# A change to a kernel

A Trainium2 kernel in raw Bass. Each change is traced through the code before it is run; then its result is given, and at the end why.

## The inputs

From the reference program:

~~~python
D_MODEL = 1024
BATCH = 1
SEQ = 1024
DEPTH = 1
GRID_W = 64
CTX_LEN = 256
EPS = 1e-6
GLA_HEADS = 4
GLA_DK = D_MODEL // 16
GLA_DV = D_MODEL // 8
GLA_QK = GLA_HEADS * GLA_DK
GLA_V = GLA_HEADS * GLA_DV
GLA_RANK = 16
GLA_TAU = 16.0
GLA_CHUNK = 16
GDN_HEADS = 4
GDN_DK = D_MODEL // 8
GDN_DV = D_MODEL // 8
GDN_QK = GDN_HEADS * GDN_DK
GDN_V = GDN_HEADS * GDN_DV
GDN_CONV_DIM = 2 * GDN_QK + GDN_V
CONV_W = 3
GDN_CHUNK = 64
D_MIX = GLA_V + GDN_V
D_FF = 4 * D_MODEL
PROJ_WIDTHS = (GLA_QK, GLA_QK, GLA_V, GLA_V, GLA_RANK, GDN_CONV_DIM, GDN_V, 2 * GDN_HEADS, 2 * GDN_HEADS)
PROJ_DIM = GLA_QK * 2 + GLA_V * 2 + GLA_RANK + GDN_CONV_DIM + GDN_V + 4 * GDN_HEADS
kernel_name = "hybrid_gla_gdn_prefix_dit"
_drawn_inputs = setup_inputs
def setup_inputs(seed: int = 0) -> dict:
    key = jax.random.key(seed)
    ks = jax.random.split(key, 20)
    f32 = jnp.float32
    def nrm(k, shape, scale):
        return jax.random.normal(k, shape, f32) * scale
    x = nrm(ks[0], (BATCH, SEQ, D_MODEL), 1.0)
    c = nrm(ks[1], (BATCH, D_MODEL), 1.0)
    ctx = nrm(ks[2], (BATCH, CTX_LEN, D_MODEL), 1.0)
    c_ctx = nrm(ks[3], (D_MODEL,), 1.0)
    w_ada = nrm(ks[4], (DEPTH, D_MODEL, 6 * D_MODEL), 0.5 * D_MODEL ** -0.5)
    b_ada = nrm(ks[5], (DEPTH, 6 * D_MODEL), 0.01)
    norm1_g = 1.0 + nrm(ks[6], (DEPTH, D_MODEL), 0.02)
    norm2_g = 1.0 + nrm(ks[7], (DEPTH, D_MODEL), 0.02)
    w_in = nrm(ks[8], (DEPTH, D_MODEL, PROJ_DIM), D_MODEL ** -0.5)
    gla_w_lr = nrm(ks[9], (DEPTH, 2, GLA_RANK, GLA_QK), GLA_RANK ** -0.5)
    gla_b_lr = nrm(ks[10], (DEPTH, 2, GLA_QK), 0.1)
    gdn_conv_w = nrm(ks[11], (DEPTH, CONV_W, GDN_CONV_DIM), CONV_W ** -0.5)
    gdn_a_log = jnp.log(jax.random.uniform(ks[12], (DEPTH, 2, GDN_HEADS), f32, 1.0, 16.0))
    dt = jnp.exp(jax.random.uniform(ks[13], (DEPTH, 2, GDN_HEADS), f32, math.log(1e-3), math.log(1e-1)))
    gdn_dt_bias = dt + jnp.log(-jnp.expm1(-dt))
    gla_norm_g = 1.0 + nrm(ks[14], (DEPTH, GLA_DV), 0.02)
    gdn_norm_g = 1.0 + nrm(ks[15], (DEPTH, GDN_DV), 0.02)
    w_out = nrm(ks[16], (DEPTH, D_MIX, D_MODEL), D_MIX ** -0.5)
    w_ff1 = nrm(ks[17], (DEPTH, D_MODEL, D_FF), D_MODEL ** -0.5)
    w_ff2 = nrm(ks[18], (DEPTH, D_FF, D_MODEL), D_FF ** -0.5)
    final_norm_g = 1.0 + nrm(ks[19], (D_MODEL,), 0.02)
    return {"x": x, "c": c, "ctx": ctx, "c_ctx": c_ctx, "w_ada": w_ada, "b_ada": b_ada,
            "norm1_g": norm1_g, "norm2_g": norm2_g, "w_in": w_in, "gla_w_lr": gla_w_lr,
            "gla_b_lr": gla_b_lr, "gdn_conv_w": gdn_conv_w, "gdn_a_log": gdn_a_log,
            "gdn_dt_bias": gdn_dt_bias, "gla_norm_g": gla_norm_g, "gdn_norm_g": gdn_norm_g,
            "w_out": w_out, "w_ff1": w_ff1, "w_ff2": w_ff2, "final_norm_g": final_norm_g}
def setup_inputs(seed=0):
    import zlib
    import numpy as np
    out = dict(_drawn_inputs(seed))
    spreads = {}
    factors = {'ctx': 3.652,
     'c_ctx': 5.712,
     'b_ada': 3.335,
     'norm1_g': 7.681,
     'norm2_g': 19.709,
     'gla_b_lr': 8.0,
     'gla_norm_g': 29.598,
     'gdn_norm_g': 29.979,
     'final_norm_g': 8.16}
    for name, (base, spread) in spreads.items():
        noise = np.random.default_rng([zlib.crc32(name.encode()), seed]).standard_normal(out[name].shape)
        drawn = base * np.exp(spread * noise) if base else spread * noise
        out[name] = __import__('jax').numpy.asarray(drawn.astype(out[name].dtype))
    for name, factor in factors.items():
        out[name] = (out[name] * factor).astype(out[name].dtype)
    return out
~~~

## The kernel

This version passes the check below. Parts that the changes do not touch are left out, as marked.

~~~python
from contextlib import ExitStack
import numpy as np
import concourse.bass as bass
from concourse import mybir
F32 = mybir.dt.float32
F32R = mybir.dt.float32r
ALU = mybir.AluOpType
ACT = mybir.ActivationFunctionType
AX = mybir.AxisListType
P = 128
D = 1024
KT = D // P
NLAT, NCTX = 1024, 256
NTOK = NLAT + NCTX
TL, TC = NLAT // P, NCTX // P
NT = TL + TC
# ... lines 17 to 33 left out
class Alloc:
# ... lines 35 to 40 left out
    def sem(self, name):
        if not self.sems:
            self.ctx.callback(self.clear_sems)
        self.sems.append(self.nc.alloc_semaphore(name=self.tag + name))
        return self.sems[-1]
# ... lines 46 to 56 left out
def modulate_phase(nc, A, K, S):
    with ExitStack() as ctx:
# ... lines 59 to 85 left out
        cols_ready, cols_done, sel_done = m.sem("cols_ready"), m.sem("cols_done"), m.sem("sel2_done")
# ... lines 87 to 89 left out
        mod_done, sc1_done = m.sem("mod_done"), m.sem("sc1_done")
        hf_act, hf_dve, hi_done, lo_done = m.sem("hf_act"), m.sem("hf_dve"), m.sem("hi_done"), m.sem("lo_done")
        small_hi = m.sem("small_hi")
        both = (ps_mod, ps_cols)
# ... lines 94 to 112 left out
        def _(sp):
            sp.dma_start(craw[:, 0, :], A["c"].rearrange("a (p k) -> p (a k)", k=KT)).then_inc(ld_c, 16)
            sp.dma_start(craw[:, 1, :], A["c_ctx"].rearrange("(p k) -> p k", k=KT)).then_inc(ld_c, 16)
# ... lines 116 to 120 left out
            sp.dma_start(K.sel[:], A["k_sel"]).then_inc(ld_sel, 16)
# ... lines 122 to 146 left out
        def _(act):
            act.wait_ge(ld_c, 32)
            act.wait_ge(pad_done, 1)
            act.activation(K.csil[:, :, 0:2].rearrange("p k v -> p v k"), craw[:], ACT.Silu).then_inc(c_silu, 1)
# ... lines 151 to 163 left out
            def turned(t):
# ... lines 165 to 223 left out
        def _(dve):
            dve.memset(K.csil[:], 0.0).then_inc(pad_done, 1)
            def variance(r):
# ... lines 227 to 229 left out
                dve.tensor_scalar(var[:, q], ss[:, q], 1.0 / D, EPS, ALU.mult, ALU.add).then_inc(var_done, 1)
            def diagonal(r):
# ... lines 232 to 235 left out
                for t in range(t0, t0 + n):
                    if t >= 4:
                        dve.wait_ge(t_ready, 2 * (t - 3))
                    dve.tensor_scalar(diag[:, t % 4], K.ident[:], rstd[:, t:t + 1], None, ALU.mult).then_inc(diag_done, 1)
            def turned(t):
# ... lines 241 to 244 left out
            def scales(g):
# ... lines 246 to 250 left out
                dve.tensor_tensor(K.mod[:, 0:16].rearrange("p (z k) v -> p z k v", z=2)[:, :, ks],
                                  both[g % 2][:, 8 * g:8 * g + 4 * n].rearrange("p (z j v) -> p z j v", z=2, j=n),
                                  K.cols[:, 0:16].rearrange("p (z k) -> p z k", z=2)[:, :, ks].unsqueeze(3).broadcast_to([P, 2, n, 2]),
                                  ALU.add).then_inc(mod_done, 1)
                dve.wait_ge(mod_done, g + 1)
                dve.scalar_tensor_tensor(sc1[:, ks], K.mod[:, 8 + k:8 + k + n], 1.0,
                                         K.cols[:, 48 + k:48 + k + n].unsqueeze(2).broadcast_to([P, n, 2]),
                                         ALU.add, ALU.mult).then_inc(sc1_done, 1)
# ... lines 259 to 279 left out
            dve.tensor_reduce(sel2[:], K.sel[:, 0:8].rearrange("p (n v) -> p v n", v=2), AX.X, ALU.add).then_inc(sel_done, 1)
# ... lines 281 to 289 left out
            dve.tensor_copy(K.cols[:], ps_cols[:, :100]).then_inc(cols_done, 1)
# ... lines 291 to 321 left out
        def _(pe):
# ... lines 323 to 345 left out
            def select(g):
                n = GROUPS[g][1]
                pe.wait_ge(row_done, g + 1)
                if g == 0:
                    pe.wait_ge(sel_done, 1)
                if g == 1:
                    pe.wait_ge(cols_done, 1)
                if g >= 2:
                    pe.wait_ge(mod_done, g - 1)
# ... lines 355 to 375 left out
def project_phase(nc, A, K, S):
    with ExitStack() as ctx:
        m = Alloc(nc, ctx, "proj_")
        W = 256
        UNITS = [("small", 0, 48, 0),
# ... lines 381 to 387 left out
        NU = len(UNITS)
        VA = [un[0] for un in UNITS].index("va")
        LRSEG = (2, 0, 1)
        PW = C + 1
        raw = m.sb("raw", [P, 2, KT, W])
        whi = m.sb("whi", [P, 2, KT, W], F32R)
        wlo = m.sb("wlo", [P, 2, KT, W], F32R)
        room = m.sb("room", [P, 11520])
        tok_sb = room[:, :2560].rearrange("p (x t n) -> p x t n", x=2, n=P)
        u_sb, y_sb, sq_sb = (room[:, 2560 + NTOK * i:2560 + NTOK * (i + 1)] for i in range(3))
        z_sb, n_sb = (room[:, 6400 + 2560 * i:8960 + 2560 * i].rearrange("p (x n) -> p x n", x=2) for i in range(2))
# ... lines 399 to 405 stand in the diff
        eps = m.sb("eps", [P, 1])
# ... lines 407 to 412 stand in the diff
        za = m.sb("za", [P, NT, 8])
        zb = m.sb("zb", [P, NT, 8])
        zc = m.sb("zc", [P, NT, 8])
        ps_main = m.ps("ps_main", [P, 3, 512])
        ps_sq = m.ps("ps_sq", [P, 3, 512])
# ... lines 418 to 423 left out
        ss_ready, lnss_done, rs_done, n_done = m.sem("ss_ready"), m.sem("lnss_done"), m.sem("rs_done"), m.sem("n_done")
        tr_ready, tr_out = m.sem("tr_ready"), m.sem("tr_out")
        st_n = [m.sem("st_n0"), m.sem("st_n1")]
# ... lines 427 to 433 stand in the diff
        lr_ready, lr_abs, lr_exp, lr_ln, lr_done = (m.sem(n) for n in ("lr_ready", "lr_abs", "lr_exp", "lr_ln", "lr_done"))
        ab_act, ab_dve = m.sem("ab_act"), m.sem("ab_dve")
        SEG = [(0, 512), (512, 512), (1024, 256)]
# ... lines 437 to 447 stand in the diff
        st_g = [m.sem(f"st_g{i}") for i in range(4)]
        LAST_GATE = NU - 1
        rowt = sum_m[:80].rearrange("p x d n -> p (x d n)")[:, :3 * P]
        outs = []
        for u, (kind, _, width, h0) in enumerate(UNITS):
            if kind == "small":
                for s in range(3):
                    outs.append((u, kind, 0, s))
            elif kind in ("k", "v", "q", "ka", "qa"):
# ... lines 457 to 463 left out
        for i, (u, kind, j, _) in enumerate(outs):
# ... lines 465 to 469 left out
        def n_norm(i):
            return sum(k != "v" for k in kinds[:i])
        def n_turn(i):
            return sum(k != "q" for k in kinds[:i])
# ... lines 474 to 477 left out
        CTX = 4
        KIN, QIN = LEVELS, LEVELS + 1
# ... lines 480 to 486 stand in the diff
                return 3 * j + s if kind == "ka" else 6 + 2 * j + s
            if kind in ("va", "gate"):
                return 10 + NT * (u - VA) + j if kind == "va" else 10 + 2 * NT + TL * (u - VA - 2) + j
# ... lines 490 to 496 stand in the diff
        def item(i):
            part, kind = ITEMS[i]
# ... lines 499 to 501 left out
            return t0, n, kind, slots[SLOT[i]], cs, off, z
# ... lines 503 to 509 left out
        def _(sp):
            wv = A["w_in"].rearrange("(k p) n -> p k n", p=P)
            def load_unit(u):
                kind, col, width, _ = UNITS[u]
                if u >= 3:
                    sp.wait_ge(lo_done, u - 2)
# ... lines 516 to 529 stand in the diff
            sp.dma_start(alog[:], A["gdn_a_log"].rearrange("z h -> (z h)").partition_broadcast(P)).then_inc(ld_s, 16)
            sp.dma_start(dtb[:], A["gdn_dt_bias"].rearrange("z h -> (z h)").partition_broadcast(P)).then_inc(ld_s, 16)
            def load_sums():
                sp.wait_ge(main_ready, 3)
                for x, n in enumerate(("k_tri", "k_trix", "k_chunk")):
                    sp.dma_start(sum_m[:, x], A[n]).then_inc(ld_sums, 16)
            def store_item(i):
                t0, n, kind, w, _, _, _ = item(i)
                sp.wait_ge(wt_done, i + 1)
                if kind == KIN:
                    s = pos_of(t0)
                    dst = S["kin"][s:s + n]
                elif kind == QIN:
                    dst = S["qin"][t0:t0 + n]
                else:
                    dst = S["wl"][t0:t0 + n, :, kind]
                w = w.rearrange("p (z t n) -> p z t n", z=2, t=n)
                for z in range(2):
                    sp.dma_start(dst[:, :, z].rearrange("t p a n -> p t (a n)"), w[:, z]).then_inc(st_w[SLOT[i]], 16)
            def store_gate(t):
# ... lines 550 to 586 stand in the diff
            pool.memset(eps[:], EPS).then_inc(init_done, 1)
            pool.memset(raT[:], 1.0).then_inc(init_done, 1)
            pool.memset(restart[:], 1.0).then_inc(init_done, 1)
            pool.wait_ge(init_done, 3)
            pool.memset(restart[:].rearrange("p (x n) -> p x n", n=PW)[:, :, 0], 0.0).then_inc(init_done, 1)
            def store_norm(i):
                u, j = conv_tiles[i]
                head = UNITS[u][3] + j
                n = n_norm(i)
# ... lines 596 to 618 left out
            pool.wait_ge(main_out, out_by[VA - 1])
# ... lines 620 to 622 left out
            nt = 0
            for u, (kind, _, _, h0) in enumerate(UNITS):
                if kind in ("va", "gate"):
                    for t in range(TL if kind == "gate" else NT):
# ... lines 627 to 635 left out
                        pool.dma_start(dst, t_sb[:, nt % 4]).then_inc(st_t[nt % 4], 16)
# ... lines 637 to 640 left out
            for i in range(4):
                pool.wait_ge(st_t[i], 16 * ((nt + 3 - i) // 4))
# ... lines 643 to 646 left out
        def _(act):
# ... lines 648 to 658 left out
            def finish_conv(i):
                kind = kinds[i]
                act.wait_ge(conv_done, i + 1)
                if i >= 2:
                    act.wait_ge(n_done, n_norm(i - 1))
# ... lines 664 to 668 left out
                if kind != "v":
                    act.wait_ge(z_done, i + 1)
                    if n_norm(i):
                        act.wait_ge(ss_ready, n_norm(i))
                        act.wait_ge(n_done, n_norm(i))
                    act.activation(sq_sb[:, :n], z_sb[:, i % 2, :n], ACT.Square).then_inc(sq_done, 1)
            def finish_norm(i):
# ... lines 676 to 682 left out
                act.activation(sq_sb[:, :n], ps_sq[:, :, :].rearrange("p s n -> p (s n)")[:, :n], ACT.Ln,
                               bias=eps[:]).then_inc(lnss_done, 1)
                act.wait_ge(lnss_done, k + 1)
                act.activation(sq_sb[:, :n], sq_sb[:, :n], ACT.Exp, scale=-0.5).then_inc(rs_done, 1)
            act.wait_ge(init_done, 2)
            split(1)
            nt = 0
# ... lines 690 to 695 stand in the diff
                act.activation(lr_e[:, b, :n], ps_sq[:, j % 3, :n], ACT.Abs).then_inc(lr_abs, 1)
                act.wait_ge(lr_abs, j + 1)
                act.activation(lr_e[:, b, :n], lr_e[:, b, :n], ACT.Exp, scale=-1.0).then_inc(lr_exp, 1)
                act.wait_ge(lr_exp, j + 1)
                act.activation(lr_e[:, b, :n], lr_e[:, b, :n], ACT.Ln, bias=1.0).then_inc(lr_ln, 1)
            def weight_exp(i):
                t0, n, kind, w, cs, off, z = item(i)
                log_exp()
                act.wait_ge(df_done, i + 1)
                if kind < KIN:
                    act.activation(w, w, ACT.Exp, scale=GLA_DECAY).then_inc(ex_done, 1)
                    return
                mine, half_ = (0, 1) if kind == KIN else (1, 0)
                rows = lambda x: w[:, 512 * x:512 * x + 512].rearrange("p (x n) -> p x n", n=C)
                direct = view(cs, off + (z if kind == KIN else 1), [[PW, 8], [1, C]])
                act.activation(rows(mine), rows(mine), ACT.Exp, scale=GLA_DECAY)
                act.activation(rows(half_), direct, ACT.Exp, scale=GLA_DECAY).then_inc(ex_done, 1)
            def chunk_rates(x):
# ... lines 714 to 720 left out
                for z in range(2):
                    act.activation(K.ga_a[:, s:s + 2 * n, z].rearrange("p (t c) a -> p t a c", c=2),
                                   view(cs, 4 * n * PW * z + C, [[4 * PW, n], [2 * PW, 2], [PW, 2]]),
                                   ACT.Exp, scale=GLA_DECAY).then_inc(rate_out, 1)
            for i, (u, kind, j, s) in enumerate(outs):
                act.wait_ge(main_ready, i + 1)
                if kind == "small":
# ... lines 728 to 730 left out
                    if s == 2:
                        log_exp()
                        act.wait_ge(ab_turned, 1)
                        act.activation(small[:].rearrange("p t n -> p (t n)"), ps_sq[:, 0, :NT * 16], ACT.Copy).then_inc(ab_out, 1)
# ... lines 735 to 752 left out
                elif kind in ("ka", "qa"):
                    t0, n = SEG[s]
                    if kind == "ka" and j == 0 and s == 0:
# ... lines 756 to 760 left out
                    if kind == "ka" and j == 0 and s == 0:
                        finish_norm(len(conv_tiles) - 1)
                else:
                    if u == LAST_GATE and j >= 4:
# ... lines 765 to 770 stand in the diff
                                   ACT.Silu if kind == "gate" else ACT.Copy).then_inc(main_out, 1)
                    nt += 1
                    if (u, j) == (VA, 3):
# ... lines 774 to 781 left out
                    if (u, j) == (VA + 1, 3):
                        act.wait_ge(row_ready, 1)
                        act.activation(rowt, ps_tr[:80, 1, :3 * P], ACT.Copy).then_inc(row_out, 1)
                    if (u, j) == (VA + 1, 4):
                        for x in (2, 0, 1):
                            chunk_rates(x)
# ... lines 788 to 795 stand in the diff
        def _(dve):
            step = [0]
            def then_step(ins):
                step[0] += 1
                ins.then_inc(conv_step, 1)
                dve.wait_ge(conv_step, step[0])
# ... lines 802 to 828 left out
            def norm(cn):
# ... lines 830 to 832 left out
                k = n_norm(cn)
                n = NLAT if kind == "q" else NTOK
                dve.wait_ge(rs_done, k + 1)
                if k >= 2:
                    dve.wait_ge(st_n[k % 2], stored_n(k))
                if 2 <= k < 6:
# ... lines 839 to 849 stand in the diff
                k = n_turn(cn)
                if k >= 2 and 0 in groups:
                    dve.wait_ge(st_tok[k % 2], 32 * (k // 2))
# ... lines 853 to 861 left out
            dve.tensor_tensor(za[:], small[:, :, 0:8], dtb[:].unsqueeze(1).broadcast_to([P, NT, 8]),
                              ALU.add).then_inc(ab_dve, 1)
# ... lines 864 to 877 left out
            def rates(j):
                x = LRSEG[j // 4]
                n, cs = SEG[x][1] // P, cs_of[x]
                if j == 0:
                    for b in range(2):
                        dve.wait_ge(st_n[b], 4 * 16 + 2 * 16)
                    dve.memset(view(room[:, 5120:9280], 0, [[PW, 64]]), 0.0).then_inc(pad_done, 1)
                    dve.memset(view(cs_ctx, 0, [[PW, 16]]), 0.0).then_inc(pad_done, 1)
# ... lines 886 to 894 left out
                last.then_inc(lr_done, 1)
                if j % 4 == 3:
                    dve.wait_ge(lr_done, j + 1)
                    for x in range(4 * n):
                        at = slice(2 * PW * x, 2 * PW * (x + 1))
                        last = dve.tensor_tensor_scan(cs[:, at], restart[:], cs[:, at], 0.0, ALU.mult, ALU.add)
                    last.then_inc(cs_done, 1)
            def weight_sums(i):
                t0, n, kind, w, cs, off, z = item(i)
# ... lines 904 to 909 stand in the diff
                ahead, past, half_ = off, off + z, 8 * C
                if kind >= KIN:
                    src, to = (ahead, 0) if kind == KIN else (past - 1, half_)
                    ends = ahead if kind == KIN else past
                    dve.tensor_tensor(view(w, to, [[C, 8], [1, C]]), view(cs, ends + C, [[PW, 8], [0, C]]),
# ... lines 915 to 924 left out
            def weigh(i):
                t0, n, kind, w, _, _, _ = item(i)
                dve.wait_ge(ex_done, i + 1)
                dve.wait_ge(main_out, out_by[VA - 2] if kind == KIN else out_by[VA - 1])
                w = w.rearrange("p (z t n) -> p z t n", z=2, t=n)
                if kind >= KIN:
                    by = qk[:, t0:t0 + n, 1 if kind == KIN else 0].rearrange("p t a n -> p t (a n)").unsqueeze(1).broadcast_to([P, 2, n, 2 * P])
                else:
                    by = qk[:, t0:t0 + n].rearrange("p t z a n -> p z t (a n)")
                dve.tensor_tensor(w, w, by, ALU.mult).then_inc(wt_done, 1)
            def token_scales():
# ... lines 936 to 939 left out
                dve.scalar_tensor_tensor(K.sm[:, :, :, 0], K.egc, -1.0, K.beta[:], ALU.mult, ALU.mult).then_inc(sm_dve, 1)
# ... lines 941 to 946 left out
            for i, (u, kind, j, s) in enumerate(outs):
# ... lines 948 to 953 left out
                    turn_out(cn - 2, (2,))
                if kind == "ka" and j == 0 and s == 0:
                    norm(len(conv_tiles) - 1)
                if (u, kind, j) == (VA, "va", 6):
                    token_scales()
# ... lines 959 to 988 stand in the diff
                    pe.wait_ge(ld_s, 64)
# ... lines 990 to 1001 stand in the diff
                    last = pe.transpose(ps_sq[:, 0, t * 16:(t + 1) * 16], raT[32:48, t * P:(t + 1) * P], K.ident[32:48, 32:48])
                last.then_inc(ab_turned, 1)
            def running_sums():
# ... lines 1005 to 1008 left out
                for x in range(2):
                    for d in range(2):
                        pe.matmul(ps_tr[:, 0, 80 * x + 40 * d:80 * x + 40 * d + 40], sum_m[:, x, d], la(d), start=True, stop=True)
# ... lines 1012 to 1020 left out
            def sums(cn):
# ... lines 1022 to 1025 left out
                if k:
                    pe.wait_ge(lnss_done, k)
# ... lines 1028 to 1033 left out
            def turn(cn, groups):
# ... lines 1035 to 1037 left out
                if kinds[cn] == "k":
                    pe.wait_ge(n_done, n_norm(cn) + 1)
# ... lines 1040 to 1052 left out
            for i, (u, kind, j, s) in enumerate(outs):
# ... lines 1054 to 1058 left out
                if kind == "small":
                    t0, n = SEG[s]
                    for k in range(KT):
                        last = mm3(pe, ps_main[:width, i % 3, :n], K.ws_hi[:, k], K.ws_lo[:, k],
                                   K.hhi[:, k, t0:t0 + n], K.hlo[:, k, t0:t0 + n], k == 0, k == KT - 1)
                    last.then_inc(main_ready, 1)
                elif kind in ("va", "gate"):
                    ts = slice(j * P, (j + 1) * P)
                    if (u, j) == (VA, 0):
                        running_sums()
                    if (u, j) == (VA + 1, 0):
                        turn_rows()
                    for k in range(KT):
# ... lines 1072 to 1082 stand in the diff
                    for k in range(KT):
                        last = mm3(pe, ps_main[:, i % 3, :n], whi[:, b, k, cs], wlo[:, b, k, cs],
                                   K.hhi[:, k, t0:t0 + n], K.hlo[:, k, t0:t0 + n], k == 0, k == KT - 1)
                    last.then_inc(main_ready, 1)
                    cn = conv_no.get((u, j), len(conv_tiles) if (kind, j) == ("ka", 0) else 0)
                    last_s = 1 if kind == "q" else 2
                    if kind == "k" and cn == 0 and s == 0:
                        turn_small()
                    if cn >= 1 and s == (0 if kind == "ka" else 1):
# ... lines 1092 to 1100 stand in the diff
        m = Alloc(nc, ctx, "mix_")
        R2 = range(2)
        lev_m, inc_m, str_m = m.sb("lev_m", [P, 2, LEVELS, C]), m.sb("inc_m", [P, 2, C]), m.sb("str_m", [P, 2, C])
# ... lines 1104 to 1161 left out
        bank = lambda b: b[:].rearrange("p (h j) -> p h j", h=NH)
# ... lines 1163 to 1171 left out
        def _(sp):
# ... lines 1173 to 1241 left out
            def step(p, r):
# ... lines 1243 to 1262 left out
        def _(pool):
            pool.memset(st[:], 0.0).then_inc(init_done, 1)
            def weigh(s):
                pool.wait_ge(ld_rows, 128 * (s + 1))
                if s == 0:
                    pool.wait_ge(ld_inc, 32)
                pool.tensor_tensor(bbc[:], bbc[:], str_m[:].unsqueeze(2).broadcast_to([P, 2, NH, C]),
                                   ALU.mult).then_inc(bm_done, 1)
                pool.wait_ge(bm_done, s + 1)
                pool.wait_ge(e_done, s + 1)
                pool.tensor_tensor(bbc[:], ebc[:], bbc[:], ALU.mult).then_inc(eb_done, 1)
                if lat(s):
                    pool.wait_ge(eb_done, s + 1)
                    pool.tensor_tensor(ebc[:], ebc[:], inc_m[:].unsqueeze(2).broadcast_to([P, 2, NH, C]),
                                       ALU.mult).then_inc(em_done, 1)
            def scale_queries(s):
# ... lines 1279 to 1281 left out
                pool.tensor_tensor(qc[s % 2][:], qc[s % 2][:], egb[:], ALU.mult).then_inc(qd_done, 1)
            def decay_state(s, n):
# ... lines 1284 to 1286 left out
                for d in R2:
                    pool.tensor_tensor(st[:, d], st[:, d], aB[:, part(d, n), d, pos(d, s)].unsqueeze(2).broadcast_to([P, NH, P]),
                                       ALU.mult).then_inc(sta_done[d], 1)
            weigh(0)
            def step(p, r):
# ... lines 1292 to 1301 left out
        def _(act):
# ... lines 1303 to 1354 left out
            def step(p, r):
# ... lines 1356 to 1380 left out
        def _(dve):
            def system(s):
                dve.wait_ge(eb_done, s + 1)
                for b in R2:
                    dve.wait_ge(kk_ready[b], s + 1)
                    dve.tensor_tensor(gt[:, b], cells(pd[b]), bbc[:, b], ALU.mult).then_inc(g0_done[b], 1)
                    if lat(s):
                        dve.wait_ge(em_done, s - TC + 1)
                        dve.tensor_tensor(att[s % 2][:, b], cells(pd[b], 1), ebc[:, b], ALU.mult).then_inc(at_done[b], 1)
# ... lines 1390 to 1400 left out
            def inverse(s):
                dve.wait_ge(g_ready, LEVELS * (s + 1))
                for b in R2:
                    dve.tensor_tensor(tt[:, b], eye[:].unsqueeze(1).broadcast_to([P, NH, C]), cells(pd[b], 1),
                                      ALU.add).then_inc(tt_done[b], 1)
            def scale_weight(k):
# ... lines 1407 to 1411 left out
                dve.scalar_tensor_tensor(w, w, ngain[:, k // NH:k // NH + 1], gt1[:], ALU.mult, ALU.mult).then_inc(wo_scaled, 1)
            def residual(s, n):
                dve.wait_ge(ks_ready, 2 * s + n + 1)
                dve.wait_ge(bv_done, s + 1)
                for h in range(NH):
                    dve.scalar_tensor_tensor(rr[:, h], pr[0][:, head(h)], smn[:, n, s, 0, h:h + 1], vtn[:, n, h],
                                             ALU.mult, ALU.add).then_inc(r_done, 1)
            def state(s, n):
                dve.wait_ge(ds_ready, 2 * s + n + 1)
                for d in R2:
                    dve.wait_ge(sta_done[d], 2 * s + n + 1)
                    dve.tensor_tensor(st[:, d], st[:, d], bank(pr[d]), ALU.add).then_inc(st_done[d], 1)
            def outputs(s):
                if s - TC >= TL // 2:
                    dve.wait_ge(o_ready, s - TC + 1)
                    for d in R2:
                        o = K.xo[:, pos(d, s) - TC, V_A:]
                        dve.tensor_tensor(o, o, po[d][:], ALU.add).then_inc(o_out[d], 1)
            def accumulate(s, g):
                to = atg[:].rearrange("p (a x) j -> p x a j", x=2)
# ... lines 1432 to 1448 left out
            def advance(s):
                for c in R2:
# ... lines 1451 to 1455 left out
                    to = 2 * s + c
                    for a in R2:
                        dve.scalar_tensor_tensor(K.ga_st[:, to, 0, a], K.ga_st[:, to - 1, 0, a], K.ga_a[:, to, 0, a:a + 1],
                                                 K.ga_st[:, to, 0, a], ALU.mult, ALU.add).then_inc(scan, 1)
            def context_back(i):
                to = 2 * TC - 2 - i
                if i:
                    dve.wait_ge(scan_back, 2 * i)
                for a in R2:
                    dve.scalar_tensor_tensor(K.ga_st[:, to, 1, a], K.ga_st[:, to + 1, 1, a], K.ga_a[:, to, 1, a:a + 1],
                                             K.ga_st[:, to, 1, a], ALU.mult, ALU.add).then_inc(scan_back, 1)
# ... lines 1467 to 1469 left out
            def step(p, r):
# ... lines 1471 to 1505 left out
        def _(pe):
# ... lines 1507 to 1659 left out
            def step(p, r):
# ... lines 1661 to 1715 left out
def merge_phase(nc, A, K, S):
    with ExitStack() as ctx:
# ... lines 1718 to 1744 left out
        def _(sp):
# ... lines 1746 to 1749 left out
            def gate(t):
                if t >= 2:
                    sp.wait_ge(gated, t - 1)
                sp.dma_start(gates[:, t % 2], S["gate"][tile(t)]).then_inc(ld_gates[t % 2], 16)
# ... lines 1754 to 1784 left out
        def _(pool):
# ... lines 1786 to 1788 left out
            def gate(t):
                pool.wait_ge(ld_gates[t % 2], 16 * (t // 2 + 1))
                pool.wait_ge(sq_done, t + 1)
                pool.tensor_tensor(K.xo[:, tile(t)], K.xo[:, tile(t)], gates[:, t % 2], ALU.mult).then_inc(gated, 1)
# ... lines 1793 to 1864 left out
        def _(dve):
# ... lines 1866 to 1868 left out
            def output(t, i):
# ... lines 1870 to 1872 left out
                dve.tensor_tensor(K.xo[:, tile(t), cs], xs[:, t % 2, cs], ps_p[:, i], ALU.add).then_inc(K.x1_done, 1)
            def add_states(t):
                dve.wait_ge(inter_ready, t + 1)
                for x in range(2):
                    o = K.xo[:, tile(t), 0:V_A].rearrange("p (a x n) -> p a x n", a=2, x=2)[:, :, x]
                    dve.tensor_tensor(o, o, ps_o[:, t % 2, x, 0:2 * P].rearrange("p (a n) -> p a n", a=2),
                                      ALU.add).then_inc(o_done, 1)
            def squares_sum(t):
# ... lines 1881 to 1883 left out
                dve.tensor_reduce(ss[:], sq[:].rearrange("p (h n) -> p h n", n=P), AX.X, ALU.add).then_inc(ss_done, 1)
            def scale(t):
# ... lines 1886 to 1888 left out
                dve.tensor_tensor(o, o, rs[:].unsqueeze(2).broadcast_to([P, 8, P]), ALU.mult).then_inc(y_done, 1)
# ... lines 1890 to 1895 left out
            def advance(to, done):
                if done:
                    dve.wait_ge(scan, done)
                for a in range(2):
                    dve.scalar_tensor_tensor(K.ga_st[:, to, 1, a], K.ga_st[:, to + 1, 1, a], K.ga_a[:, to, 1, a:a + 1],
                                             K.ga_st[:, to, 1, a], ALU.mult, ALU.add).then_inc(scan, 1)
# ... lines 1902 to 1905 left out
            def normalise():
                dve.wait_ge(xss_done, TL - 2)
                dve.tensor_scalar(K.x1_var[:, 2:], K.x1_ss[:, 2:], 1.0 / D, EPS, ALU.mult, ALU.add).then_inc(xvar_done, 1)
                dve.wait_ge(xrs_done, 1)
                for t in range(TL - 2):
# ... lines 1911 to 1913 left out
                    dve.tensor_scalar(x, x, K.x1_rs[:, tile(t):tile(t) + 1], None, ALU.mult).then_inc(xn_done, 1)
# ... lines 1915 to 2012 left out
def mlp_phase(nc, A, K, S, out):
# ... lines 2014 to 2031 left out
    with ExitStack() as ctx:
# ... lines 2033 to 2080 left out
        ld_a, ld_b = sems("ld_a0 ld_a1"), sems("ld_b11 ld_b21 ld_b12 ld_b22")
# ... lines 2082 to 2414 left out
        def _(dve):
# ... lines 2416 to 2581 left out
            def take(n, r):
                g, i = n // 7, n % 7
                a, c = target[i]
                to = acc[:, 4 * a + 2 * r:4 * a + 2 * r + 2, halves(c)]
# ... lines 2586 to 2647 left out
        def _(pe):
# ... lines 2649 to 2663 left out
            for n, (p, i) in enumerate(hidden):
# ... lines 2665 to 2674 left out
                if i == M1:
                    after(pe, c12_done, p - 1)
                    to = qbank(p)
                elif i == M6:
                    pe.wait_ge(s1_done, p + 1)
                    to = qbank(p)
                elif i == M5:
                    pe.wait_ge(s2_done, p + 1)
                    to = qbank(p)
                elif i == M3:
                    pe.wait_ge(s3_done, p + 1)
                    to = qbank(p)
                elif i == M2:
                    after(pe, c11_done, p - 1)
                    to = mbank(p)
                elif i == M7:
                    after(pe, c21_done, p - 1)
                    to = rbank(p)
                else:
                    pe.wait_ge(c22_done, p + 1)
                    to = rbank(p)
# ... lines 2696 to 2718 left out
def masks():
# ... lines 2720 to 2737 left out
    sel = np.zeros((P, 9))
# ... lines 2739 to 2753 left out
    S = {n: nc.dram_tensor("s_" + n, s, F32, kind=SCRATCH).ap() for n, s in dram.items()}
    K = Kept()
    with ExitStack() as ctx:
        m = Alloc(nc, ctx)
        K.stored = ctx.enter_context(nc.semaphore("stored"))
        K.ident = m.sb("ident", [P, P])
        K.mod = m.sb("mod", [P, 48, 2])
        K.gdn_la = m.sb("gdn_la", [P, 2, NT, NH])
        K.beta = m.sb("beta", [P, 2, NT, NH])
        K.ga_a = K.beta[:].rearrange("p d t h -> p (d t h)").rearrange("p (s z a) -> p s z a", z=2, a=2)
        K.gt2 = m.sb("gt2", [P, D])
        K.sm, K.smn = (K.gt2[:, 320 * x:320 * (x + 1)].rearrange("p (d t z h) -> p d t z h", d=2, t=NT, z=4) for x in range(2))
        K.gcol, K.egc = (K.gt2[:, 640 + 80 * x:720 + 80 * x].rearrange("p (d t h) -> p d t h", d=2, t=NT) for x in range(2))
        K.aB = K.gt2[:, 800:960].rearrange("p (c d t h) -> p c d t h", c=2, d=2, t=NT)
        with ExitStack() as ctx_h:
            mh = Alloc(nc, ctx_h)
            K.ones = mh.sb("ones", [P, P])
            K.cols = mh.sb("cols", [P, 100])
            K.csil = mh.sb("csil", [P, KT, 32])
            K.sel = mh.sb("sel", [P, 9])
# ... lines 2774 to 2778 left out
        K.x1_done = ctx.enter_context(nc.semaphore("x1_done"))
        K.x1_saved = [ctx.enter_context(nc.semaphore(f"x1_saved{h}")) for h in range(3)]
        K.spare = K.gdn_la[:].rearrange("p d t h -> p (d t h)")
        K.x1_ss, K.x1_var, K.x1_ln, K.x1_rs = (K.spare[:, TL * i:TL * (i + 1)] for i in range(4))
        K.ctx_xo = ExitStack()
        K.xo = Alloc(nc, K.ctx_xo).sb("xo", [P, TL, D])
# ... lines 2785 to 2808 left out
~~~

## The check

Each version is built for the chip and then run in the instruction-level simulator with its race detector on. The run must end, and the outputs must be finite and agree with the reference within bounds. A version can fail by a data race, a semaphore race, a deadlock, NaN or inf, wrong values, a read of memory that it has not written, or a refusal by the build. The simulator fills memory that was never written with NaN and refuses most reads of bytes that still belong to an earlier tile. The race detector takes semaphore waits and drains, with what follows from them, as order. Queue order serves between TensorE's matmuls and transposes, except in the row-tile case below; on another engine it does not order a compute instruction's write after an earlier compute instruction's read, whatever the distance. It also counts as data races, when nothing orders them, two engines on one PSUM bank and 32-partition quadrant, reads included; two matmuls from different row tiles of one tiling mode into one bank and quadrant; and two Pool instructions in which different Q7 cores both read or both write the same 16 partitions, the cores being counted from each operand's start partition. A wait on an engine's compute instruction covers its earlier compute instructions. Most reads of SBUF or PSUM bytes last written under another tensor's name are refused, padding included.

## Change 1, to the kernel above

~~~diff
--- before.py
+++ after.py
@@ -399,7 +399,6 @@
         qk = room[:, :5120].rearrange("p (t z a n) -> p t z a n", t=NT, z=2, a=2)
         cs_ctx = m.sb("cs_ctx", [P, 1040])[:]
         cs_of = [room[:, 5120:7200], room[:, 7200:9280], cs_ctx]
-        slots = [room[:, x:x + 1024] for x in (9280, 10304, 0)]
         restart = m.sb("restart", [P, 2 * PW])
         t_sb = m.sb("t_sb", [P, 4, W])
         small = m.sb("small", [P, NT, 16])
@@ -407,6 +406,8 @@
         wlr = m.sb("wlr", [RANK + 1, 512])
         raT = m.sb("raT", [48, NTOK])
         lr_e = m.sb("lr_e", [P, 2, 512])
+        lr_flat = lr_e[:].rearrange("p x n -> p (x n)")
+        slots = [room[:, 9280:10304], room[:, 10304:11328], lr_flat, room[:, 0:1024]]
         alog = m.sb("alog", [P, 8])
         dtb = m.sb("dtb", [P, 8])
         nea = m.sb("nea", [P, 8])
@@ -427,7 +428,7 @@
         st_tok, st_qk = [m.sem("st_tok0"), m.sem("st_tok1")], m.sem("st_qk")
         pad_done = m.sem("pad_done")
         cs_done, df_done, ex_done, wt_done, rate_out = (m.sem(n) for n in ("cs_done", "df_done", "ex_done", "wt_done", "rate_out"))
-        st_w = [m.sem(f"st_w{i}") for i in range(3)]
+        st_w = [m.sem(f"st_w{i}") for i in range(4)]
         st_t = [m.sem(f"st_t{i}") for i in range(4)]
         conv_step = m.sem("conv_step")
         init_done, rt_out, ab_turned, ab_out = m.sem("init_done"), m.sem("rt_out"), m.sem("ab_turned"), m.sem("ab_out")
@@ -437,11 +438,14 @@
         LATE0 = 2 * D
         NLATE = (NADA - LATE0) // P
         sum_m = m.sb("sum_m", [P, 3, 2, P])
-        arow = sum_m[:, 1:3].rearrange("p x d n -> p (x d n)")[:, 2 * P:4 * P].rearrange("p (x n) -> p x n", n=P)
-        late = [cs_ctx[:, :KT * P], lr_e[:].rearrange("p x n -> p (x n)"), room[:, 4 * KT * P:5 * KT * P]]
+        NROW, LAG = 6, 4
+        arow = t_sb[:, 0:3].rearrange("p x (y n) -> p (x y) n", n=P)
+        brow = t_sb[:, 3].rearrange("p (x n) -> p x n", n=P)
+        late = [cs_ctx[:, :KT * P], lr_flat]
         NL = len(late)
-        ld_a = [m.sem(f"ld_a{i}") for i in range(NL)]
-        ar_ready, ar_out, sel_done = m.sem("ar_ready"), m.sem("ar_out"), m.sem("sel_done")
+        ld_a = [m.sem(f"ld_a{i}") for i in range(4)]
+        ar_step = [m.sem(f"ar_step{i}") for i in range(2)]
+        ar_ready, sel_done, mod_done = m.sem("ar_ready"), m.sem("sel_done"), m.sem("mod_done")
         ld_sums, ab_kept, g_ready = m.sem("ld_sums"), m.sem("ab_kept"), m.sem("pg_ready")
         sm_act, sm_dve, row_ready, row_out, st_row = (
             m.sem("psm_act"), m.sem("psm_dve"), m.sem("row_ready"), m.sem("row_out"), m.sem("st_row"))
@@ -480,7 +484,7 @@
         REST = [QIN] + list(range(LEVELS))
         ITEMS = ([(CTX, KIN), (0, KIN), (1, KIN)] + [(x, kind) for x in (0, 1) for kind in REST]
                  + [(x, kind) for x in (2, 3) for kind in [KIN] + REST])
-        SLOT = [i % 2 if i < 12 else i % 3 for i in range(len(ITEMS))]
+        SLOT = [i % 3 if i < 12 else i % 4 for i in range(len(ITEMS))]
         uses = lambda i: SLOT[:i].count(SLOT[i])
         def tick(u, kind, j, s):
             if kind in ("ka", "qa"):
@@ -490,7 +494,10 @@
             return -1
         starts = [6, 7, 8] + [10 + 8 * i // 5 for i in range(len(ITEMS) - 3)]
         SUMS_AT = {n: i for i, n in enumerate(starts)}
-        WEIGH_AT = {n + 1: i for i, n in enumerate(starts)}
+        EXP_AT = {n + 1: i for i, n in enumerate(starts)}
+        weighed = [n for n in starts[1:]] + [starts[-1] + 2]
+        conv_outs = [i for i, o in enumerate(outs) if o[1] in ("k", "v", "q")]
+        LATE_AT = {i: g for g, i in enumerate(conv_outs)}
         GATE0 = 10 + 2 * NT
         def rates_at(n):
             return (2 * n - 6, 2 * n - 5) if 3 <= n < 9 else ()
@@ -516,14 +523,10 @@
                 sp.dma_start(raw[:, u % 2], wv[:, :, col:col + width]).then_inc(ld_w[u % 2], 16)
             av = A["w_ada"].rearrange("(p k) n -> p k n", k=KT)
             def load_late(g):
-                if g < NL:
-                    sp.wait_ge(wt_done, 1)
-                    sp.wait_ge(lr_done, 12)
-                    sp.wait_ge(rate_out, 2)
-                else:
+                if g >= NL:
                     sp.wait_ge(ar_ready, g - NL + 1)
                 c0 = LATE0 + g * P
-                sp.dma_start(late[g % NL].rearrange("p (k n) -> p k n", n=P), av[:, :, c0:c0 + P]).then_inc(ld_a[g % NL], 16)
+                sp.dma_start(late[g % NL].rearrange("p (k n) -> p k n", n=P), av[:, :, c0:c0 + P]).then_inc(ld_a[g % 4], 16)
             load_unit(1)
             sp.dma_start(wlr[0:RANK, :], A["gla_w_lr"].rearrange("z r n -> r z n")).then_inc(ld_s, 16)
             sp.dma_start(wlr[RANK:RANK + 1, :], A["gla_b_lr"].rearrange("(a z) n -> a (z n)", a=1)).then_inc(ld_s, 16)
@@ -550,37 +553,37 @@
                 sp.wait_ge(main_out, out_by[(LAST_GATE, "gate", t)])
                 nt = NSTORES - TL + t
                 sp.dma_start(S["gate"][t, :, 3 * W:4 * W], t_sb[:, nt % 4]).then_inc(st_g[t % 4], 16)
+            def store_items(first, tick):
+                while first < len(ITEMS) and weighed[first] <= tick:
+                    store_item(first)
+                    first += 1
+                return first
             load_unit(2)
             load_sums()
-            for u in range(3, NU):
+            load_late(0)
+            load_late(1)
+            load_unit(3)
+            g = 2
+            for u in range(4, VA + 1):
                 load_unit(u)
-                if u == VA + 2:
-                    for i in range(3):
-                        store_item(i)
-                if u == VA + 3:
-                    for i in range(3, 9):
-                        store_item(i)
-                if u == VA + 4:
-                    for i in range(9, 11):
-                        store_item(i)
-                    for g in range(NL):
-                        load_late(g)
-                    for i in range(11, 15):
-                        store_item(i)
-            done = 15
-            for g in range(NL, NLATE):
-                load_late(g)
-                for i in range(done, len(ITEMS)):
-                    if starts[i] + 1 - GATE0 <= g - NL:
-                        store_item(i)
-                        done = i + 1
-                if g - 4 >= NLATE - TL:
-                    store_gate(g - 4 - NLATE + TL)
-            for t in range(TL - 4, TL):
+                upto = min(sum(o[0] <= u - 3 for o in outs) - 3 + NL, NLATE) if u < VA else NLATE
+                for g in range(g, upto):
+                    load_late(g)
+                g = upto
+            load_unit(VA + 1)
+            load_unit(VA + 2)
+            done = 0
+            for u, upto in ((VA + 3, 10), (VA + 4, 10 + NT), (VA + 5, GATE0)):
+                done = store_items(done, upto)
+                load_unit(u)
+            for t in range(TL):
+                done = store_items(done, GATE0 + 3 * TL + t)
                 store_gate(t)
+            for i in range(done, len(ITEMS)):
+                store_item(i)
             for i in range(4):
                 sp.wait_ge(st_g[i], 32)
-            for i in range(3):
+            for i in range(4):
                 sp.wait_ge(st_w[i], 32 * SLOT.count(i))
         @block.gpsimd
         def _(pool):
@@ -690,6 +693,8 @@
             def rates(j):
                 n, b = SEG[LRSEG[j // 4]][1], j % 2
                 log_exp()
+                if j == 0:
+                    act.wait_ge(ar_ready, NLATE)
                 act.wait_ge(lr_ready, j + 1)
                 if j >= 2:
                     act.wait_ge(lr_done, j - 1)
@@ -765,6 +770,8 @@
                         act.wait_ge(st_g[j % 4], 16)
                     elif nt >= 4:
                         act.wait_ge(st_t[nt % 4], 16 * (nt // 4))
+                    elif nt == 0:
+                        act.wait_ge(sel_done, NLATE)
                     if kind == "gate":
                         table[0] = "silu"
                     act.activation(t_sb[:, nt % 4], ps_main[:, i % 3, :W],
@@ -788,8 +795,8 @@
                 n = tick(u, kind, j, s)
                 for x in rates_at(n):
                     rates(x)
-                if n in SUMS_AT:
-                    weight_exp(SUMS_AT[n])
+                if n in EXP_AT:
+                    weight_exp(EXP_AT[n])
                 if u >= 1 and i + 1 == out_by[u - 1] + 1 and u + 1 < NU:
                     split(u + 1)
         @block.vector
@@ -839,11 +846,26 @@
                     dve.wait_ge(tr_ready, NTR * (k - 1))
                 dve.scalar_tensor_tensor(n_sb[:, k % 2, :n], z_sb[:, cn % 2, :n], GDN_SCALE if kind == "q" else 1.0,
                                          sq_sb[:, :n], ALU.mult, ALU.mult).then_inc(n_done, 1)
-            def late_out(g):
-                dve.wait_ge(ar_ready, g + 1)
-                if g >= 2:
-                    dve.wait_ge(sel_done, g - 1)
-                dve.tensor_copy(arow[:, g % 2], ps_sq[:, 2 * (g % 2), :P]).then_inc(ar_out, 1)
+            def late_sum(g):
+                a, b, step = arow[:, g % NROW], brow[:, g % 2], ar_step[g % 2]
+                w = late[g % NL].rearrange("p (k n) -> p k n", n=P)
+                before = 8 * (g // 2)
+                dve.wait_ge(ld_a[g % 4], 16 * (g // 4 + 1))
+                if g >= NROW:
+                    dve.wait_ge(sel_done, g - NROW + 1)
+                for k in range(KT):
+                    to, c = (a, b)[k % 2], K.csil[:, k, 0:1]
+                    if k < 2:
+                        dve.tensor_scalar(to, w[:, k], c, None, ALU.mult).then_inc(step, 1)
+                    else:
+                        dve.wait_ge(step, before + k - 1)
+                        dve.scalar_tensor_tensor(to, w[:, k], c, to, ALU.mult, ALU.add).then_inc(step, 1)
+                dve.wait_ge(step, before + KT)
+                dve.tensor_tensor(a, a, b, ALU.add).then_inc(ar_ready, 1)
+            def late_kept():
+                dve.wait_ge(sel_done, NLATE)
+                dve.tensor_copy(K.mod[:, 32:40, 1], K.cols[:, 56:64])
+                dve.tensor_tensor(K.mod[:, 16:48, 0], ps_sq[:, 2, 256:256 + NLATE], K.cols[:, 16:48], ALU.add).then_inc(mod_done, 1)
             def turn_out(cn, groups):
                 if cn < 0 or kinds[cn] == "q":
                     return
@@ -904,6 +926,8 @@
                 if uses(i):
                     dve.wait_ge(st_w[SLOT[i]], 32 * uses(i))
                 elif SLOT[i] == 2:
+                    dve.wait_ge(lr_done, 12)
+                elif SLOT[i] == 3:
                     dve.wait_ge(wt_done, 10)
                     dve.wait_ge(st_qk, 16)
                 dve.wait_ge(cs_done, 1 if i == 0 else 2 if ITEMS[i][0] < 2 else 3)
@@ -959,30 +983,19 @@
                 n = tick(u, kind, j, s)
                 for x in rates_at(n):
                     rates(x)
-                if n in WEIGH_AT:
-                    weigh(WEIGH_AT[n])
+                if n == 2:
+                    late_kept()
                 if n in SUMS_AT:
                     weight_sums(SUMS_AT[n])
-                if kind == "gate":
-                    late_out((u - NU + 4) * TL + j)
+                    if SUMS_AT[n]:
+                        weigh(SUMS_AT[n] - 1)
+                if i in LATE_AT:
+                    late_sum(LATE_AT[i])
                 if u >= 1 and i + 1 == out_by[u - 1] + 1 and u + 1 < NU:
                     split(u + 1)
-            dve.wait_ge(sel_done, NLATE)
-            dve.tensor_copy(K.mod[:, 32:40, 1], K.cols[:, 56:64])
-            dve.tensor_tensor(K.mod[:, 16:48, 0], ps_sq[:, 1, :NLATE], K.cols[:, 16:48], ALU.add)
+            weigh(len(ITEMS) - 1)
         @block.tensor
         def _(pe):
-            def late_columns(g):
-                pe.wait_ge(ld_a[g % NL], 16 * (g // NL + 1))
-                if g == 0:
-                    pe.wait_ge(lnss_done, 8)
-                if g >= 2:
-                    pe.wait_ge(ar_out, g - 1)
-                w = late[g % NL].rearrange("p (k n) -> p k n", n=P)
-                for k in range(KT):
-                    q = slice(32 * (k % 4), 32 * (k % 4) + 32)
-                    last = pe.matmul(ps_sq[q, 2 * (g % 2), :P], K.csil[:, k, :], w[:, k, :], start=(k < 4), stop=(k >= 4))
-                last.then_inc(ar_ready, 1)
             def rates(j):
                 if j == 0:
                     pe.wait_ge(rt_out, 3)
@@ -990,12 +1003,14 @@
                     pe.wait_ge(lnss_done, 8)
                 if j >= 3:
                     pe.wait_ge(lr_done, j - 2)
+                if j == 5:
+                    pe.wait_ge(mod_done, 1)
                 t0, n = SEG[LRSEG[j // 4]]
                 pe.matmul(ps_sq[:, j % 3, :n], wlr[:, j % 4 * P:(j % 4 + 1) * P], raT[0:RANK + 1, t0:t0 + n], start=True,
                           stop=True).then_inc(lr_ready, 1)
             def late_turn(g):
-                pe.wait_ge(ar_out, g + 1)
-                pe.matmul(ps_sq[:, 1, g:g + 1], arow[:, g % 2], K.sel[:, 8:9], start=True, stop=True).then_inc(sel_done, 1)
+                pe.wait_ge(ar_ready, g + 1)
+                pe.matmul(ps_sq[:, 2, 256 + g:257 + g], arow[:, g % NROW], K.ones[:, 0:1], start=True, stop=True).then_inc(sel_done, 1)
             def turn_small():
                 pe.wait_ge(main_out, 3)
                 for t in range(NT):
@@ -1072,11 +1087,6 @@
                         last = mm3(pe, ps_main[:, i % 3, :width], K.hhi[:, k, ts], K.hlo[:, k, ts],
                                    whi[:, b, k, :width], wlo[:, b, k, :width], k == 0, k == KT - 1)
                     last.then_inc(main_ready, 1)
-                    if kind == "gate":
-                        g = (u - NU + 4) * TL + j
-                        late_columns(g)
-                        if g:
-                            late_turn(g - 1)
                 else:
                     t0, n = SEG[s]
                     cs = slice(j * P, (j + 1) * P)
@@ -1092,9 +1102,13 @@
                         sums(cn - 1)
                     if kind in ("k", "v", "q") and s >= last_s - 1:
                         turn(cn - 2, (0, 1) if s < last_s else (2,))
+                    if LATE_AT.get(i, 0) >= LAG:
+                        late_turn(LATE_AT[i] - LAG)
+                    if (kind, j, s) == ("ka", 0, 0):
+                        for g in range(NLATE - LAG, NLATE):
+                            late_turn(g)
                     for x in rates_at(tick(u, kind, j, s)):
                         rates(x)
-            late_turn(NLATE - 1)
 def mix_phase(nc, A, K, S):
     LAST = LEVELS - 1
     with ExitStack() as ctx:
~~~

### Trace

1. Hunks, in order.
- `slots` goes from three to four; slot 2 is now `lr_flat` (`lr_e`), slot 3 is `room[:, 0:1024]`. `st_w` gets four semaphores.
- `arow` (6 rows) and `brow` (2 rows) move into `t_sb`; `late` has two buffers, `cs_ctx` and `lr_flat`. `ld_a` has four semaphores; `ar_step`, `mod_done` are new and `ar_out` goes.
- `SLOT`, `EXP_AT`, `weighed`, `LATE_AT` are new schedules.
- `load_late` loses its opening waits; the SP loop is reordered.
- ACT: `ar_ready` wait before `rates(0)`, `sel_done` wait before the first `t_sb` write.
- DVE: `late_sum` replaces PE `late_columns`; `late_kept` runs at tick 2; `weigh` trails by one item.
- PE: `late_turn` writes `ps_sq[:, 2, 256+g]`; `rates` waits `mod_done` at j = 5.

2. Counts. `NLATE` = (6144 − 2048)/128 = 32. Conv outputs: k 4×3, v 4×3, q 4×2 = 32, so `LATE_AT` covers g = 0..31 at i = 3..34. Units: small, six conv, ka = 7, qa = 8, va = 9 and 10, gate = 11..14. Ticks: ka 0–5, qa 6–9, va 10–29, gate 30–61.

3. Can the `load_late` schedule stall `load_unit`? At u = 4 the bound is 9 − 3 + 2 = 8, so g = 2..7; g = 7 waits `ar_ready` 6, which `late_sum(5)` at i = 8 gives. `load_unit(5)` needs `lo_done` 3, from `split(3)` at i = 9, after `late_sum(6)`, already loaded. At u = 9 `load_unit(9)` needs the split at g = 28's step, and loads 30 and 31 wait `ar_ready` 29 and 30. No cycle.

4. Buffer reuse by the loads. Load g waits `ar_ready` g − 1, so `late_sum(g-2)` has finished. Before its final add, `dve.wait_ge(step, before + KT)` covers every read of w. Trip g = 0: `before` = 0, k = 2 waits 1, the end waits 8; g = 2 has before 8. Even and odd g use separate semaphores. `ld_a[g % 4]` never has two loads in flight, as load g+4 waits for `ar_ready` g+3. Closed.

5. `arow` slot: g ≥ 6 waits `sel_done` g − 5, so `late_turn(g-6)` has read it. `brow` slot g % 2: `late_sum(g)` writes the row that the add of g − 2 read. That write is k = 1, with no wait on `ar_ready` by DVE itself; for g ≥ 6 the `sel_done` wait implies `ar_ready` g − 5 only. Load g waited for `ar_ready` g − 1, and DVE waits for that load through `ld_a`, so the add of g − 2 is covered. For g < 2 there is no earlier row. Closed by `load_late`.

6. `t_sb` then goes to ACT: `act.wait_ge(sel_done, NLATE)` at nt = 0 implies all sums and turns. `lr_e`: `act.wait_ge(ar_ready, NLATE)` at j = 0. `cs_ctx`: DVE's memset follows its own `step` waits. Each is covered.

7. Values: `K.csil[:, k, 0:1]` is the silu of c for row p·8+k, and `av` uses the same "(p k)" split; the sum over partitions with `K.ones` gives the product, provided `ones` holds 1.0, whose writer is left out.

8. Slots. Slot 2 first serves item 2 at tick 8, after `rates(11)`, and waits `lr_done` 12. Slot 3 first serves item 15 and waits `wt_done` 10; part 0 items are 1 and 3..9, all counted. Item 12 reuses slot 0 after item 9, item 16 after item 12. `weigh(i-1)` at `starts[i]` needs exp at `starts[i-1]+1`, never a later tick.

9. SP stores: with LEVELS = 6 (its definition is left out) there are 33 items. Items 0–2 precede `load_unit(12)`, whose `lo_done` 10 comes at tick 10, after `weigh(2)`. Item 32 is stored at t = 4 and needs DVE's closing `weigh`; ACT by then needs only gate stores 0–3, already issued. No deadlock.

10. PSUM bank 2 during the conv tiles. `late_turn(0)` runs at g = 4, that is cn = 1, s = 1, directly after `sums(0)`. ACT's `Ln` reads `ps_sq` flattened up to n, and `norm` uses n = `NTOK` = 1280 for k, so the read reaches bank 2, columns 0–255. Question: does PE wait for that `Ln` before writing column 256? `late_turn` waits only for `ar_ready` 1, and `lnss_done` is awaited only by the next `sums`. The ACT step that calls `finish_norm` is left out; the last call shares its step (ka, 0, 0) with the last `sums`. If the others do too, `Ln` overlaps the late turns of that step and the two following. Disjoint columns do not help: the PSUM page of the Trainium skill says to guard by bank × quadrant, not by address. This is very likely a conflict, with its placement unseen.

11. A second meeting in bank 2, on printed lines. `late_kept` at DVE tick 2 reads `ps_sq[:, 2, 256:288]` and increments `mod_done`. PE `rates(0)` and `rates(1)` run at tick 3 and use banks 0 and 1. At tick 4 `rates(2)` writes `ps_sq[:, 2, :256]`, because `LRSEG[0]` = 2 and that segment has n = 256. Its data columns miss 256–287, but bank and all four quadrants are the same.

12. Is j = 2 ordered after the read? `rt_out` and `lnss_done` come at j = 0 and say nothing of `late_kept`. The `lr_done` wait starts at j = 3. `pe.wait_ge(mod_done, 1)` stands at j = 5, chosen for the overwrite of columns 256 onward. `split(8)` is issued by DVE at tick 0, before `late_kept`. ACT's wait for `lr_done` 1 before j = 2 orders ACT's read only, not PE's write. The waits for a free `ps_main` slot are left out; printed `main_out` increments come from ACT, whose steps here wait for `ar_ready`, not `mod_done`. Nothing printed orders the matmul of j = 2 against the DVE read.

13. Does the reverse order exist, `late_kept` after j = 2? It waits only for `sel_done` 32, given by `late_turn(31)` at tick 0, before tick 4. So the pair is unordered both ways.

14. Weighing: loads, slots and stores close. The bank 2 pairs, TensorE write against ACT `Ln` and TensorE `rates(2)` against DVE `late_kept`, stay open, and the detector counts them by bank and quadrant whatever the columns. The conv pair would be met first, and the second rests on printed waits. The forecast is a data race on PSUM bank 2 of `ps_sq`.

Verdict before the run: it fails with a data race (chance of passing: 8 in 100).

### Result

The version failed with a data race.

~~~text
PsumBankConflict: PSUM bank conflict (core 0): Activation READ(ps_sq) and the earlier PE WRITE(ps_sq) both use PSUM bank 5, partitions 0-31, and nothing orders them: the earlier instruction is PE instruction #408 and engine Activation is only synchronized with PE instructions through #407.
Prior Instruction I-3083 :  PE Matmult wait:S[proj_ar_ready]>=2 out=[dt.float32@ps_sq_set+1281:[[1536, 128], [1, 1]]] in=[dt.float32@ones_set:[[128, 128], [1, 1]], dt.float32@t_sb_set+128:[[1024, 128], [1, 128]]] start_tensor_calc=True stop_tensor_calc=True tile_size=(128, 128) tile_position=(0, 0)  update:S[proj_sel_done]++1
Current Instruction I-1041 : ACT Activation wait:S[proj_ss_ready]>=1 out=[dt.float32@room_set+5120:[[11520, 128], [1, 1280]]] in=[dt.float32@ps_sq_set:[[1536, 128], [1, 1280]], dt.float32@eps_set:[[1, 128], [1, 1]], 1, 0] func=ActivationFunctionType.Ln  update:S[proj_lnss_done]++1
~~~

## Trying a fix

Step 10 found this. `ps_sq_set+1281` is column 257 of `ps_sq[:, 2]`, `late_turn(1)`; the Activation is the 1280-wide `Ln`, in PSUM bank 5. Turns need `lnss_done` for every issued `sums`, best just before the next. Steps 11 and 12's pair needs `mod_done` at j = 2.

~~~diff
--- before.py
+++ after.py
@@ -439,5 +439,5 @@
         NLATE = (NADA - LATE0) // P
         sum_m = m.sb("sum_m", [P, 3, 2, P])
-        NROW, LAG = 6, 4
+        NROW, LAG = 6, 3
         arow = t_sb[:, 0:3].rearrange("p x (y n) -> p (x y) n", n=P)
         brow = t_sb[:, 3].rearrange("p (x n) -> p x n", n=P)
@@ -1004,5 +1004,5 @@
                 if j >= 3:
                     pe.wait_ge(lr_done, j - 2)
-                if j == 5:
+                if j == 2:
                     pe.wait_ge(mod_done, 1)
                 t0, n = SEG[LRSEG[j // 4]]
@@ -1012,4 +1012,5 @@
                 pe.wait_ge(ar_ready, g + 1)
                 pe.matmul(ps_sq[:, 2, 256 + g:257 + g], arow[:, g % NROW], K.ones[:, 0:1], start=True, stop=True).then_inc(sel_done, 1)
+            late_next = 0
             def turn_small():
                 pe.wait_ge(main_out, 3)
@@ -1100,12 +1101,13 @@
                         turn_small()
                     if cn >= 1 and s == (0 if kind == "ka" else 1):
+                        if n_norm(cn - 1):
+                            pe.wait_ge(lnss_done, n_norm(cn - 1))
+                        upto = LATE_AT[i] - LAG + 1 if i in LATE_AT else NLATE
+                        for g in range(late_next, upto):
+                            late_turn(g)
+                        late_next = upto
                         sums(cn - 1)
                     if kind in ("k", "v", "q") and s >= last_s - 1:
                         turn(cn - 2, (0, 1) if s < last_s else (2,))
-                    if LATE_AT.get(i, 0) >= LAG:
-                        late_turn(LATE_AT[i] - LAG)
-                    if (kind, j, s) == ("ka", 0, 0):
-                        for g in range(NLATE - LAG, NLATE):
-                            late_turn(g)
                     for x in rates_at(tick(u, kind, j, s)):
                         rates(x)
~~~

Each batch of turns follows the last `Ln` and precedes the `sums` that the next `Ln` awaits, so both orders hold. Batches lie at most three steps apart; with `LAG` 3 the six rows of `arow` suffice, since `late_sum(g+3)` needs only `late_turn(g-3)`. `rates(2)` now follows `late_kept`. The added waits likely bring no deadlock, as `sums` or `turn` asks the same there. Left-out lines and the reordered stores could still hide a second fault. Chance of passing: 77 in 100.

The patched version passed the check.

The pass confirms both waits together; neither hunk ran alone, and no chip run was made. Each late turn now follows the last issued norm's `Ln` and precedes the `sums` that releases the next, so the patch cures the fault. `mod_done` at j = 2 still serves j = 5 in queue order. The patch gives up the overlap of single late turns with a pending `Ln`. That the added waits cause no deadlock rested partly on left-out lines.

## Why change 1 failed

The deciding rule is in the PSUM page of the Trainium skill and in the checker text: two engines on one bank and quadrant need an order, whichever columns they touch. Before the change, `late_columns` waited for `lnss_done` 8 ahead of its bank writes, and the read that is now `late_kept` stood after the gate tiles. On a chip overlap would harm too: the page measures `PSUM_COLLISION` and wrong reads for a TensorE write with a ScalarE read, disjoint columns included.

The trace in hindsight. Step 10 decided it. It rested partly on the left-out ACT call of `finish_norm`. The message bears out the missing order, but not the supposed placement in the same step as `sums`: Activation was synchronized through #407, the instruction just before `late_turn(1)`, which is the last matmul of step i = 8. So `late_turn(0)`, at i = 7, was ordered before this `Ln`, and `late_turn(1)` was the first late turn that was not.

One clause in step 10 is false: "`lnss_done` is awaited only by the next `sums`". PE's `rates` also has `pe.wait_ge(lnss_done, 8)`, which is too late to protect the conv tiles.

Steps 11 to 13 named a second pair, `late_kept` against `rates(2)`. It is unordered on the printed lines, but no run reported it. The patched version closes it, since `mod_done` is now awaited at j = 2. Step 9's LEVELS = 6 was unseen.

To carry over. When matmuls are moved into columns of a PSUM bank that another engine reads or writes, check that each of its accesses to that bank and quadrant is ordered before or after each of the matmuls, the full width of its operand included, since disjoint columns give no protection.
